# A change to a kernel

A Trainium2 kernel in raw Bass. Each change is traced through the code before it is run; then its result is given, and at the end why.

## The inputs

From the reference program:

~~~python
D_MODEL = 1024
BATCH = 1
SEQ = 256
DEPTH = 2
D_CONV = 256
CONV_WIDTH = 3
D_SSM = 256
SSM_GROUP = 16
N_SSM_GROUPS = D_SSM // SSM_GROUP
SSM_STATE = 64
DT_MIN = 1e-3
DT_MAX = 1e-1
N_Q_HEADS = 8
N_KV_HEADS = 2
HEAD_DIM = 64
D_ATTN = N_Q_HEADS * HEAD_DIM
D_KV = N_KV_HEADS * HEAD_DIM
WINDOW = 128
BLOCK = 128
N_BRANCH = 3
D_FF = 2816
ALPHA = (2 * DEPTH) ** 0.25
BETA = (8 * DEPTH) ** -0.25
LN_EPS = 1e-5
D_IN = 3 * D_CONV + D_SSM + D_ATTN + 2 * D_KV + N_BRANCH * D_MODEL
kernel_name = 'hybrid_gated_conv_s5_swa_macaron_deepnorm'
~~~

The reference program's inputs, by name, type and shape:

~~~text
x: float32 [1, 256, 1024]
ffn1_w_gate: float32 [2, 1024, 2816]
ffn1_w_up: float32 [2, 1024, 2816]
ffn1_w_down: float32 [2, 2816, 1024]
ln1_g: float32 [2, 1024]
ln1_b: float32 [2, 1024]
w_in: float32 [2, 1024, 4864]
conv_w: float32 [2, 3, 256]
conv_b: float32 [2, 256]
ssm_a_re: float32 [2, 16, 64]
ssm_a_im: float32 [2, 16, 64]
ssm_log_dt: float32 [2, 16]
ssm_b_re: float32 [2, 16, 64, 16]
ssm_b_im: float32 [2, 16, 64, 16]
ssm_c_re: float32 [2, 16, 16, 64]
ssm_c_im: float32 [2, 16, 16, 64]
ssm_d: float32 [2, 256]
ssm_w_glu: float32 [2, 256, 256]
attn_sinks: float32 [2, 8]
w_br_conv: float32 [2, 256, 1024]
w_br_ssm: float32 [2, 256, 1024]
w_br_attn: float32 [2, 512, 1024]
w_out: float32 [2, 1024, 1024]
ln2_g: float32 [2, 1024]
ln2_b: float32 [2, 1024]
ffn2_w_gate: float32 [2, 1024, 2816]
ffn2_w_up: float32 [2, 1024, 2816]
ffn2_w_down: float32 [2, 2816, 1024]
ln3_g: float32 [2, 1024]
ln3_b: float32 [2, 1024]
~~~

## The kernel

This version passes the check below. Parts that the changes do not touch are left out, as marked.

~~~python
import math
from contextlib import ExitStack
import concourse.bass as bass
from concourse import mybir
F32 = mybir.dt.float32
F32R = mybir.dt.float32r
BF16 = mybir.dt.bfloat16
ALU = mybir.AluOpType
ACT = mybir.ActivationFunctionType
AX = mybir.AxisListType
P = 128
DEPTH, D, SEQ, DFF = 2, 1024, 256, 2816
KC = D // P
NT = SEQ // P
ALPHA = (2 * DEPTH) ** 0.25
EPS = 1e-5
UPPER_FIRST = (4, 5, 6, 7, 0, 1, 2, 3)
PAIRS = ((4, 5), (6, 7), (0, 1), (2, 3))
SLOTS = 3
CHUNK = 2048
STEPS = DFF // 256
FFN_CHUNKS = 3 * STEPS
PROJ_CHUNKS = 19
MIX_CHUNKS = PROJ_CHUNKS + 8
LAYER_CHUNKS = 2 * FFN_CHUNKS + MIX_CHUNKS
MIX0 = FFN_CHUNKS
FFN0 = (0, FFN_CHUNKS + MIX_CHUNKS)
KV, GS, QA, QB, UU, CC, HH, BB, GT, PAIR0 = range(10)
# ... lines 29 to 34 left out
HD, HEADS = 64, 8
# ... lines 36 to 42 left out
DMAS = [1] * LAYER_CHUNKS
# ... lines 44 to 50 left out
LANDED = [16 * sum(DMAS[_j] for _j in range(_k % SLOTS, _k + 1, SLOTS)) for _k in range(LAYER_CHUNKS)]
LANDED_LAYER = [16 * sum(DMAS[_s::SLOTS]) for _s in range(SLOTS)]
# ... lines 53 to 55 left out
    def __init__(self, sem, layer, before=0, unit=1):
        self.sem, self.layer, self.before, self.unit = sem, layer, before, unit
    def at(self, l, n):
        return l * (self.layer * self.unit) + (n + self.before) * self.unit
class Chain:
    def __init__(self):
        self.n = 0
    def next(self):
        self.n += 1
        return self.n
def trunk(nc, x, ffn1_w_gate, ffn1_w_up, ffn1_w_down, ln1_g, ln1_b, w_in, conv_w, conv_b,
# ... lines 67 to 70 left out
    with ctx:
# ... lines 72 to 80 left out
        raw = [sb(f"raw{s}", [P, CHUNK]) for s in range(SLOTS)]
        w_hi = [sb(f"w_hi{s}", [P, CHUNK], F32R) for s in range(SLOTS)]
        w_lo = [sb(f"w_lo{s}", [P, CHUNK], F32R) for s in range(SLOTS)]
        xT = sb("xT", [P, KC, 2, SEQ], F32R)
        xtok = sb("xtok", [P, NT, D])
        gates, xTf, gb = overlay(
            [("gates", [P, 6, NT, 512], F32)],
            [("xTf", [P, KC, SEQ], F32), ("gb", [P, 2, D], F32)])
        probsT_first = gates[:, 5, :, :].rearrange("p t (h n) -> p (t h) n", n=P)
        probsT, rows_hi, rows_lo = overlay(
# ... lines 91 to 96 stand in the diff
            [("b_blk", [P, 2, STATE_TILES, 32], F32),
             ("c_in", [P, 2, 2, 2, HD], F32)])
        bT, y_cs = overlay([("bT", [P, 2, 2, P], F32)], [("y_cs", [P, 4, 2, SEQ], F32R)])
        td, act, hid = overlay([("td", [P, 2, 2, SEQ], F32)], [("act", [P, 2, SEQ], F32), ("hid", [P, 2, SEQ], F32)])
        qT, cv_c, cv_h = overlay([("qT", [P, 4, SEQ], F32)], [("cv_c", [P, 2, SEQ], F32), ("cv_h", [P, 2, SEQ], F32)])
        hid_blocks = qT[:, 0:2, :].rearrange("p a n -> p (a n)")
        hid_turned = qT[:, 2:4, :].rearrange("p a n -> p (a n)")
        hid_by_row = hid_turned.rearrange("p (a b j) -> p b a j", a=4, b=4)
        kz = sb("kz", [P, 2, SEQ])
        vz = sb("vz", [P, 2, 2, P])
# ... lines 107 to 113 left out
        rot_c, rot_s, first_w_hi, first_w_lo = overlay(
# ... lines 115 to 120 left out
        k_tok = sw[:, 0, 0, :, 0:P]
        zero_b, uT = overlay([("zero_b", [P, 512], BF16)], [("uT", [P, 2, SEQ], F32)])
        cT = sb("cT", [P, STATE_TILES, 2, 32])
        cv_b, w_glu = overlay([("cv_b", [P, 2, SEQ], F32)], [("w_glu", [P, 2, 256], F32)])
        cv_z = sb("cv_z", [P, 2, SEQ + 2])
        ln_rows = tp[:, 0].rearrange("p a t -> p (a t)")[0:N_LN, 0:P]
        small_rows = tp[:, 1].rearrange("p a t -> p (a t)")[0:N_SMALL, 0:P]
        dt_rows = tp[:, 1].rearrange("p a t -> p (a t)")[ROW_DT:ROW_DT + 16, P:P + 2]
        lnT = sb("lnT", [P, 6, DEPTH, KC])
# ... lines 130 to 136 stand in the diff
        cw_cur = sb("cw_cur", [P, 3, 2])
        cb_cur = sb("cb_cur", [P, 2])
        d_cur = sb("d_cur", [P, 2])
        ident = sb("ident", [P, P])
        mhalf = sb("mhalf", [P, 1])
        warm = sb("warm", [P, 1])
        ps = ctx.enter_context(nc.psum_tensor("ps", [P, 8, 512], F32))
        hid_dram = nc.dram_tensor("hid_dram", (4, 32, 4, P), F32, kind="Internal").ap()
        acc = ps[:, 0:4, :].rearrange("p (t h) n -> p t h n", t=NT)
        def sem(name):
            return ctx.enter_context(nc.semaphore(name))
# ... lines 148 to 153 left out
        landed = [sem(f"landed{s}") for s in range(SLOTS)]
# ... lines 155 to 158 left out
        consts_made = sem("consts_made")
# ... lines 160 to 162 left out
        hi_made = Events(sem("hi_made"), LAYER_CHUNKS)
        lo_made = Events(sem("lo_made"), LAYER_CHUNKS, before=SLOTS)
        used = Events(sem("used"), LAYER_CHUNKS, before=SLOTS)
        half_used = Events(sem("half_used"), 2)
        silu_made = Events(sem("silu_made"), 2 * (STEPS + 1))
        h_made = Events(sem("h_made"), 2 * (STEPS + 1))
        hT_done = Events(sem("hT_done"), 2 * 2)
        blocks_made = Events(sem("blocks_made"), 2 * (STEPS - 1))
        blocks_out = Events(sem("blocks_out"), 2 * (STEPS - 1), unit=64)
        h_turned = Events(sem("h_turned"), 2 * (STEPS - 1), unit=16)
        h_hi = Events(sem("h_hi"), 2 * (STEPS + 1))
        h_lo = Events(sem("h_lo"), 2 * (STEPS + 1))
# ... lines 175 to 177 left out
        xn_made = Events(sem("xn_made"), 3 * 4)
        tp_made = Events(sem("tp_made"), 3 * NT, before=NT)
        tp_upper = Events(sem("tp_upper"), 3 * NT, before=NT)
        xTf_dve = Events(sem("xTf_dve"), 3 * 2)
        xTf_act = Events(sem("xTf_act"), 3 * 6)
# ... lines 183 to 189 stand in the diff
        state_act = Events(sem("state_act"), 4)
        state_dve = Events(sem("state_dve"), 2)
        coef_made = Events(sem("coef_made"), 2)
        cur_made = Events(sem("cur_made"), 1)
        bblk_made = Events(sem("bblk_made"), 1)
# ... lines 195 to 199 left out
        proj_read = Events(sem("proj_read"), PROJ_CHUNKS)
# ... lines 201 to 236 left out
        dve_chain, pool_chain = sem("dve_chain"), sem("pool_chain")
        def cols(slot):
            return slot[:, :].rearrange("p (c n) -> p c n", c=KC)
        def wide(slot):
            return slot[:, :].rearrange("p (c n) -> p c n", c=2)
# ... lines 242 to 245 left out
        def _(sp):
            first = [w[0].rearrange("(c p) n -> p c n", p=P) for w in (ffn1_w_gate, ffn1_w_up)]
# ... lines 248 to 268 left out
            def gate_up(w_gate, w_up, l, upper, c0):
                def parts(r):
# ... lines 271 to 279 left out
            def turn_hidden(l, n):
                sp.wait_ge(blocks_made.sem, blocks_made.at(l, n))
                for a in range(4):
                    sp.dma_start(hid_dram.rearrange("g i a r -> a i g r")[a],
                                 hid_blocks[32 * a:32 * a + 32, :].rearrange("i (g r) -> i g r", g=4)
                                 ).then_inc(blocks_out.sem, 16)
                sp.wait_ge(blocks_out.sem, blocks_out.at(l, n))
                sp.dma_start(hid_turned, hid_dram.rearrange("g i a r -> (g i) (a r)")).then_inc(h_turned.sem, 16)
            def load_ffn(l, f, w_gate, w_up, w_down, small, after_steps, before_last):
# ... lines 289 to 304 left out
                def step(i):
                    load(l, k0 + i * 3 - 1, gate_up(w_gate, w_up, l, 1, i * 256), 2)
                    turn_hidden(l, f * (STEPS - 1) + i - 1)
                    load(l, k0 + i * 3, gate_up(w_gate, w_up, l, 0, i * 256), 0)
                    load(l, k0 + i * 3 + 1, rows(w_down, l, i * 256 - 256), 1)
# ... lines 310 to 317 left out
            def q_columns(l, a):
                def parts(r):
# ... lines 320 to 328 left out
            def first_columns(l, upper):
                def parts(r):
# ... lines 331 to 334 left out
            def attn_columns(l, half):
                def parts(r):
# ... lines 337 to 341 left out
            def conv_ssm_columns(l, half):
                def parts(r):
# ... lines 344 to 414 left out
        def _(pe):
            mm = nc.tensor.matmul
            def take(l, k):
                pe.wait_ge(lo_made.sem, lo_made.at(l, k + 1))
# ... lines 419 to 438 left out
            def by_token(t, c, hi, lo, o):
                h, w, tok = cols(hi)[:, c, :], cols(lo)[:, c, :], slice(t * P, t * P + P)
# ... lines 441 to 443 left out
            def gate_up(hi, lo, t, c, bank):
                h, w = paired(hi)[:, c % 4, :], paired(lo)[:, c % 4, :]
                o, tok = ps[:, bank, :], slice(t * P, t * P + P)
# ... lines 447 to 449 left out
            def first_gate_up(l, norm, t, p):
                pe.wait_ge(x_lo.sem, x_lo.at(l, 8 * norm + 4 * t + p + 1))
                hi, lo = (first_w_hi, first_w_lo) if p < 2 else (w_hi[0], w_lo[0])
# ... lines 453 to 456 left out
            def accumulate(slot, buf, start=False, stop=False, tiles=range(NT), halves=((0, 1),), between=None):
                h, w = wide(w_hi[slot]), wide(w_lo[slot])
                for t in tiles:
                    for half in halves:
                        for c in range(2):
                            tok = slice(t * P, t * P + P)
                            for left, right, first in ((rows_hi, h, True), (rows_hi, w, False), (rows_lo, h, False)):
                                for n in half:
                                    last = mm(acc[:, t, n, :], left[:, buf, c, tok], right[:, c, n * 512:n * 512 + 512],
                                              start=start and first and c == 0,
                                              stop=stop and left is rows_lo and c == 1, skip_group_check=True)
                            if between and c == 0:
                                between()
                        if half == (0,):
                            last.then_inc(acc_done.sem, 1)
                return last
# ... lines 473 to 494 left out
            def gate_up_of_input():
# ... lines 496 to 529 left out
                last.then_inc(used.sem, 1)
                pe.wait_ge(second_lo.sem, second_lo.at(0, 0))
                for upper in range(2):
                    if upper:
                        take(0, 1)
                    for t in range(NT):
                        pe.wait_ge(x_lo.sem, 6 + 2 * t)
                        for c in (2 * upper, 2 * upper + 1):
                            last = gate_up(w_hi[0], w_lo[0], t, c, t)
                last.then_inc(used.sem, 1)
            def third_of_input():
                pe.wait_ge(third_lo, 1)
                for part in range(2):
                    if part:
                        take(0, 2)
                    for t in range(NT):
# ... lines 546 to 551 stand in the diff
                    gate_up_of_input()
                else:
                    gate_up_by_token(l, f, norm)
                def half(slot, upper):
                    for t in range(NT):
                        for c in range(4 * upper, 4 * upper + 4):
                            last = gate_up(w_hi[slot], w_lo[slot], t, c, 4 + t)
                        if t == 0:
                            first_tile = last
                    last.then_inc(used.sem, 1)
                    return first_tile
                def turn_hidden(n, t, bank):
                    pe.wait_ge(h_made.sem, h_made.at(l, n))
                    for m in range(2):
                        at = m * SEQ + t * P
                        last = nc.tensor.transpose(ps[:, bank, at:at + P], hid[:, m, t * P:t * P + P], ident[:, :])
                    last.then_inc(hT_done.sem, 1)
                def step(i):
                    pe.wait_ge(h_made.sem, h_made.at(l, s0 + i))
                    take(l, k0 + i * 3 - 1)
                    half(2, 1)
                    take(l, k0 + i * 3)
                    return half(0, 0)
                def down(i):
                    take(l, k0 + i * 3 + 1)
                    pe.wait_ge(h_lo.sem, h_lo.at(l, s0 + i))
# ... lines 578 to 581 left out
                    nc.tensor.transpose(ps[:, 7, P:P + N_SMALL], small_rows, ident[0:N_SMALL, 0:N_SMALL]
                                        ).then_inc(pro_tp, 1)
                else:
                    take(l, k0 + 2)
                    half(2, 1)
                take(l, k0 + 3)
# ... lines 588 to 597 stand in the diff
                accumulate(1, 0, tiles=(0,))
                turn_hidden(s0 + STEPS + 1, 1, 7)
                take(l, k0 + FFN_CHUNKS - 1)
                pe.wait_ge(h_lo.sem, h_lo.at(l, s0 + STEPS))
                accumulate(2, 1, stop=True, tiles=(0,), halves=((0,), (1,))).then_inc(acc_done.sem, 1)
                accumulate(1, 0, tiles=(1,)).then_inc(used.sem, 1)
                pe.wait_ge(h_lo.sem, h_lo.at(l, s0 + STEPS + 1))
                accumulate(2, 1, stop=True, tiles=(1,), halves=((0,),), between=turn)
                accumulate(2, 1, stop=True, tiles=(1,), halves=((1,),)).then_inc(used.sem, 1)
            for l in range(DEPTH):
                ffn(l, 0, -1, lambda: transposes(l, 0, 0))
                def first_products(t, p):
                    pe.wait_ge(x_lo.sem, x_lo.at(l, 4 * t + p + 1))
                    hi, lo = (kv_w_hi, kv_w_lo) if p < 2 else (w_hi[0], w_lo[0])
                    for c in PAIRS[p]:
                        last = gate_up(hi, lo, t, c, t)
                    if t and p % 2:
                        last.then_inc(used.sem, 1)
# ... lines 616 to 633 left out
                def halves(k):
                    take(l, MIX0 + k)
                    project_halves((MIX0 + k) % SLOTS, HALF_BANKS[k])
                def chunk(k):
                    take(l, MIX0 + k)
                    if k > HH:
                        pe.wait_ge(proj_read.sem, proj_read.at(l, k - 1))
# ... lines 641 to 643 left out
                def gate_by_token():
                    take(l, MIX0 + GT)
                    pe.wait_ge(proj_read.sem, proj_read.at(l, GT - 1))
# ... lines 647 to 650 left out
                    last.then_inc(used.sem, 1)
# ... lines 652 to 765 left out
                def branch(half, y, kc, yc, bank, slot):
                    h, w = paired(w_hi[slot]), paired(w_lo[slot])
                    for t in range(NT):
                        o, tok = ps[:, bank + t, :], slice(t * P, t * P + P)
                        for c in kc:
                            left = y[:, c - kc[0] + yc]
# ... lines 772 to 791 left out
                def states_out(half):
# ... lines 793 to 797 left out
                    branch(half, y_cs, range(2, 4), 2, 4, (MIX0 + CONV_SSM[half]) % SLOTS).then_inc(used.sem, 1)
# ... lines 799 to 822 left out
                output(0).then_inc(used.sem, 1)
                output(1, (0,))
                turn_sums(1)
                output(1, (1,)).then_inc(used.sem, 1)
                output(2, (0,))
                output(3, (0,), ((0,), (1,))).then_inc(acc_done.sem, 1)
                output(2, (1,)).then_inc(used.sem, 1)
                output(3, (1,), ((0,),), lambda: transposes(l, 1, 0))
                output(3, (1,), ((1,),)).then_inc(used.sem, 1)
                ffn(l, 1, 1, lambda: transposes(l, 2, 0) if l < DEPTH - 1 else None)
        @block.scalar
        def _(sc_):
            act_ = nc.scalar.activation
            def split(l, k, slot=None, land=None, after=None):
                s = k % SLOTS if slot is None else slot
                n = LANDED[k] if land is None else land
                sc_.wait_ge(landed[s], l * LANDED_LAYER[s] + n)
                sc_.wait_ge(used.sem, used.at(l, (k - SLOTS if after is None else after) + 1))
                nc.scalar.copy(w_hi[s][:, :], raw[s][:, :]).then_inc(hi_made.sem, 1)
            def split_halves(l, stage):
                k = K0[stage] + 1
                sc_.wait_ge(landed[1], l * LANDED_LAYER[1] + LANDED[k])
                sc_.wait_ge(used.sem, used.at(l, k - 1 - SLOTS + 1))
                for n, made in ((slice(0, CHUNK // 2), second_hi), (slice(CHUNK // 2, CHUNK), hi_made)):
                    nc.scalar.copy(w_hi[0][:, n], raw[1][:, n]).then_inc(made.sem, 1)
            def split_first(l, stage):
                sc_.wait_ge(landed[0], l * LANDED_LAYER[0] + LANDED[K0[stage]])
                if stage == 1:
                    sc_.wait_ge(bblk_made.sem, bblk_made.at(l, 1))
                hi = kv_w_hi if stage == 1 else first_w_hi
                nc.scalar.copy(hi[:, :], raw[0][:, :]).then_inc(hi_made.sem, 1)
            def silu(l, n, pair, bank=4, tiles=slice(0, NT)):
# ... lines 855 to 863 stand in the diff
                tok = slice(t * P, t * P + P)
                nc.scalar.copy(rows_hi[:, 1, :, tok], ps[:, bank, :].rearrange("p (m t) -> p m t", m=2)[:, :, tok]
                               ).then_inc(h_hi.sem, 1)
            def discretise(l):
                sc_.wait_ge(in_made.sem, in_made.at(l, 1))
# ... lines 869 to 873 left out
                act_(sc[:, 3, :], sc[:, 2, :], ACT.Sin, scale=0.5).then_inc(state_act.sem, 1)
            def ffn(l, f, following=None):
                k0, s0, b0 = FFN0[f], f * (STEPS + 1), f * (STEPS - 1)
                def pair(k):
                    return used.sem, used.at(l, k + 1)
                if l == 0 and f == 0:
                    sc_.wait_ge(landed[2], LANDED[2])
                    nc.scalar.copy(w_hi[2][:, 0:CHUNK // 2], raw[2][:, 0:CHUNK // 2]).then_inc(third_hi, 1)
                    nc.scalar.copy(w_hi[2][:, CHUNK // 2:CHUNK], raw[2][:, CHUNK // 2:CHUNK]).then_inc(hi_made.sem, 1)
# ... lines 883 to 886 left out
                def step(i):
                    split(l, k0 + i * 3 + 1, 1, LANDED[k0 + 1] + i * 16)
                    hidden_hi(l, b0 + i)
                    split(l, k0 + i * 3 + 2, 2, LANDED[k0 + 2] + i * 32)
                    silu(l, s0 + i + 1, pair(k0 + i * 3))
                    split(l, k0 + i * 3 + 3, 0, LANDED[k0] + i * 32 + 32)
                step(1)
                if not f:
# ... lines 895 to 902 stand in the diff
                silu(l, s0 + STEPS, (half_used.sem, half_used.at(l, f + 1)), 4, slice(0, 1))
                silu(l, s0 + STEPS + 1, pair(k0 + FFN_CHUNKS - 3), 4, slice(1, 2))
                last_hidden_hi(l, 2 * f + 1, 0, 6)
                if following:
                    split_halves(*following)
                last_hidden_hi(l, 2 * f + 2, 1, 7)
            def x_split(ks, t):
                tok = slice(t * P, t * P + P)
                nc.scalar.copy(xT[:, ks, 0, tok], xTf[:, ks, tok]).then_inc(x_hi.sem, 1)
            def norm(l, norm_):
                def evacuate(t, p, n):
# ... lines 914 to 918 left out
                    sc_.wait_ge(xTf_act.sem, xTf_act.at(l, norm_ * 6 + n))
                    x_split(slice(PAIRS[p][0], PAIRS[p][1] + 1), t)
                sc_.wait_ge(tp_upper.sem, tp_upper.at(l, norm_ * NT + 1))
                evacuate(0, 0, 1)
                evacuate(0, 1, 2)
                sc_.wait_ge(tp_made.sem, tp_made.at(l, norm_ * NT + 1))
                evacuate(0, 2, 3)
                evacuate(0, 3, 4)
                sc_.wait_ge(tp_upper.sem, tp_upper.at(l, norm_ * NT + 2))
                evacuate(1, 0, 5)
                evacuate(1, 1, 6)
                for p in (2, 3):
                    sc_.wait_ge(xTf_dve.sem, xTf_dve.at(l, norm_ * 2 + p - 1))
                    x_split(slice(PAIRS[p][0], PAIRS[p][1] + 1), 1)
            def turn_input():
                def cast(t, upper):
                    made = tp_upper if upper else tp_made
                    ks, tok = (slice(4, KC) if upper else slice(0, 4)), slice(t * P, t * P + P)
# ... lines 937 to 943 left out
                for c in range(2):
                    nc.scalar.copy(paired(first_w_hi)[:, c, :], paired(raw[0])[:, c, :]).then_inc(first_hi, 1)
                cast(1, 1)
                sc_.wait_ge(landed[0], LANDED[0])
                nc.scalar.copy(paired(first_w_hi)[:, 2:4, :], paired(raw[0])[:, 2:4, :]).then_inc(hi_made.sem, 1)
# ... lines 949 to 951 left out
                nc.scalar.copy(w_hi[0][:, 0:CHUNK // 2], raw[1][:, 0:CHUNK // 2]).then_inc(second_hi.sem, 1)
                sc_.wait_ge(landed[1], LANDED[1])
                nc.scalar.copy(w_hi[0][:, CHUNK // 2:CHUNK], raw[1][:, CHUNK // 2:CHUNK]).then_inc(hi_made.sem, 1)
            for l in range(DEPTH):
# ... lines 956 to 959 left out
                def bank(k):
                    return ps[:, 4 + k % 2, :]
                def read(k, dst):
                    sc_.wait_ge(used.sem, used.at(l, MIX0 + k + 1))
                    if k in HALF_BANKS:
                        b = HALF_BANKS[k]
                        nc.scalar.copy(dst, ps[:, b:b + 2, 0:SEQ]).then_inc(proj_read.sem, 1)
                    else:
                        nc.scalar.copy(dst, bank(k).rearrange("p (m t) -> p m t", m=2)).then_inc(proj_read.sem, 1)
                def gate_first(k, src, dst):
                    sc_.wait_ge(used.sem, used.at(l, MIX0 + k + 1))
                    act_(dst, src, ACT.Sigmoid).then_inc(proj_read.sem, 1)
                def gate(p, t):
                    if t:
                        sc_.wait_ge(used.sem, used.at(l, MIX0 + PAIR0 + 2 * p + 2))
                    else:
                        sc_.wait_ge(tile_done.sem, tile_done.at(l, p + 1))
                    act_(gates[:, p + 1, t, :], ps[:, 5 - t, :], ACT.Sigmoid).then_inc(proj_read.sem, 1)
# ... lines 978 to 984 left out
                def normalise(S, blk):
                    for head in range(HEADS):
                        last = act_(S[:, head, :], S[:, head, :], ACT.Copy, scale=rden[:, blk, head:head + 1])
                    last.then_inc(probs_made.sem, 1)
                def probs_out(g):
                    sc_.wait_ge(pT_done.sem, pT_done.at(l, g + 1))
                    b = (6, 0, 2)[g]
                    held, i = (probsT_first, 0) if g == 2 else (probsT, 8 * g)
                    nc.scalar.copy(held[:, i:i + 8, :].rearrange("p i (h q) -> p h i q", h=2),
                                   ps[:, b:b + 2, :].rearrange("p h (i q) -> p h i q", i=8)).then_inc(pT_made.sem, 1)
                def attn_hi(n, blk):
                    sc_.wait_ge(pv_done.sem, pv_done.at(l, n))
# ... lines 997 to 1011 stand in the diff
                nc.scalar.copy(bT[:, :, :, :], b_ps)
                cT_ = cT[:, :, :, :].rearrange("p (u q) r n -> p u q r n", u=2)
                for h in range(2):
                    half, n = slice(HD * h, HD * h + HD), slice(16 * h, 16 * h + 16)
# ... lines 1016 to 1025 stand in the diff
                split(l, MIX0 + 6)
                read(UU, uT[:, :, :])
                split(l, MIX0 + 7)
                read(CC, cv_c[:, :, :])
                split(l, MIX0 + 8)
                states(0)
# ... lines 1032 to 1067 left out
                nc.scalar.copy(y_cs[:, 0:2, 0, :], cv_h[:, :, :]).then_inc(yc_hi.sem, 1)
# ... lines 1069 to 1081 left out
                nc.scalar.copy(y_cs[:, 2:4, 0, :], td[:, 1]).then_inc(ys_hi.sem, 1)
                split(l, MIX0 + 21)
                def sum_hi_(j):
# ... lines 1085 to 1087 left out
                    bank = (0, 1, 6, 7)[j]
# ... lines 1089 to 1106 left out
        def _(pool):
            links = Chain()
# ... lines 1109 to 1128 left out
            for l in range(DEPTH):
                pool.wait_ge(cur_made.sem, cur_made.at(l, 1))
                n = 1
                while n < SEQ:
                    k = min(STATE_TILES, 512 // n)
                    for t in range(0, STATE_TILES, k):
# ... lines 1135 to 1140 left out
                        tt(t0, c, cn, ALU.mult).then_inc(pool_chain, 1)
                        pool.wait_ge(pool_chain, links.next())
                        tt(t1, s, sn, ALU.mult).then_inc(pool_chain, 1)
                        pool.wait_ge(pool_chain, links.next())
                        tt(rot_c[:, tl, n:2 * n], t0, t1, ALU.subtract).then_inc(pool_chain, 1)
                        pool.wait_ge(pool_chain, links.next())
                        tt(t0, s, cn, ALU.mult).then_inc(pool_chain, 1)
                        pool.wait_ge(pool_chain, links.next())
                        tt(t1, c, sn, ALU.mult).then_inc(pool_chain, 1)
                        pool.wait_ge(pool_chain, links.next())
                        tt(rot_s[:, tl, n:2 * n], t0, t1, ALU.add).then_inc(pool_chain, 1)
                        pool.wait_ge(pool_chain, links.next())
# ... lines 1153 to 1155 left out
                pool.wait_ge(proj_read.sem, proj_read.at(l, HH + 1))
                tt(cv_z[:, :, 2:SEQ + 2], cv_c[:, :, :], cv_h[:, :, :], ALU.mult).then_inc(cz_made.sem, 1)
# ... lines 1158 to 1160 left out
        def _(dve):
            links = Chain()
            tt, ts, stt = nc.vector.tensor_tensor, nc.vector.tensor_scalar, nc.vector.scalar_tensor_tensor
            copy = nc.vector.tensor_copy
            def f32(t):
                return t.bitcast(F32)
            def rest(l, k, slot=None):
                s = k % SLOTS if slot is None else slot
                dve.wait_ge(hi_made.sem, hi_made.at(l, k + 1))
                tt(w_lo[s][:, :], raw[s][:, :], f32(w_hi[s][:, :]), ALU.subtract).then_inc(lo_made.sem, 1)
            def rest_halves(l, stage):
                k = K0[stage] + 1
                def half(lower):
                    if lower:
                        dve.wait_ge(hi_made.sem, hi_made.at(l, k + 1))
# ... lines 1176 to 1178 left out
                    tt(w_lo[0][:, n], raw[1][:, n], f32(w_hi[0][:, n]), ALU.subtract).then_inc(made.sem, 1)
                return half
            def rest_first(l, stage, between=None):
                dve.wait_ge(hi_made.sem, hi_made.at(l, K0[stage] + 1))
                hi, lo = (kv_w_hi, kv_w_lo) if stage == 1 else (first_w_hi, first_w_lo)
# ... lines 1184 to 1187 left out
                last.then_inc(lo_made.sem, 1)
            def hidden(l, n, bank=4, tiles=slice(0, NT)):
                dve.wait_ge(silu_made.sem, silu_made.at(l, n))
                tt(hid[:, :, :].rearrange("p m (t n) -> p t m n", t=NT)[:, tiles],
                   act[:, tiles, :].rearrange("p t (m n) -> p t m n", m=2),
                   ps[:, bank + tiles.start:bank + tiles.stop, 256:512].rearrange("p t (m n) -> p t m n", m=2), ALU.mult
                   ).then_inc(h_made.sem, 1)
            def blocks_turned(l, n):
                dve.wait_ge(h_made.sem, h_made.at(l, n))
# ... lines 1197 to 1206 stand in the diff
                tok = slice(t * P, t * P + P)
                tt(rows_lo[:, 1, :, tok], ps[:, bank, :].rearrange("p (m t) -> p m t", m=2)[:, :, tok],
                   f32(rows_hi[:, 1, :, tok]), ALU.subtract).then_inc(h_lo.sem, 1)
            def ffn(l, f, early=None, late=None, second_step=None, following=None):
                k0, s0 = FFN0[f], f * (STEPS + 1)
# ... lines 1212 to 1220 left out
                def step(i):
                    rest(l, k0 + i * 3 + 1, 1)
                    hidden_lo(l, s0 + i)
                    rest(l, k0 + i * 3 + 2, 2)
                    hidden(l, s0 + 1 + i)
                    blocks_turned(l, s0 + 1 + i)
                    rest(l, k0 + i * 3 + 3, 0)
                step(1)
                if early:
                    early()
                if second_step:
                    step(2)
                    second_step()
                with dve.Fori(3 if second_step else 2, STEPS - 1) as i:
# ... lines 1235 to 1242 stand in the diff
                    hidden(l, s0 + STEPS + 1, 4, slice(1, 2))
                    last_hidden_lo(l, s0 + STEPS, 0, 6)
                if following:
                    rest_first(*following, last_tiles)
                    second = rest_halves(*following)
# ... lines 1248 to 1251 left out
                return lambda: last_hidden_lo(l, s0 + STEPS + 1, 1, 7)
            def x_rest(l, norm_, t, p):
                dve.wait_ge(x_hi.sem, x_hi.at(l, norm_ * 8 + 4 * t + p + 1))
                ks, tok = slice(PAIRS[p][0], PAIRS[p][1] + 1), slice(t * P, t * P + P)
                tt(xT[:, ks, 1, tok], xTf[:, ks, tok], f32(xT[:, ks, 0, tok]), ALU.subtract).then_inc(x_lo.sem, 1)
            def norm(l, norm_, k, scale, second=None, final=False, gap=None):
                def residual(t, ns):
                    at = slice(512 * ns.start, 512 * ns.stop)
# ... lines 1260 to 1284 stand in the diff
                    if between:
                        between()
                    if h:
                        dve.wait_ge(res_made.sem, res_made.at(l, norm_ * NT + t + 1))
                    else:
                        dve.wait_ge(dve_chain, links.next())
                def acc(n):
# ... lines 1292 to 1316 stand in the diff
                    residual_stats(1, 0, acc(3))
                    stats(1, 0)
                    ahead(1)
                    residual_stats(1, 1, last_used)
                    stats(1, 1).then_inc(dve_chain, 1)
                    ahead(2)
                    deviation(1)
                    ahead(3)
                else:
                    residual_stats(1, 0, acc(3))
                    stats(1, 0)
                    ahead(0)
                    residual_stats(1, 1, last_used)
                    ahead(1)
                    stats(1, 1).then_inc(dve_chain, 1)
# ... lines 1332 to 1344 stand in the diff
                    for c in PAIRS[p]:
                        last = ts(xTf[:, c, P:2 * P], ps[:, 4, c * P:c * P + P],
                                  ln_cur[:, 2 * (norm_ % 3), c:c + 1], ln_cur[:, 2 * (norm_ % 3) + 1, c:c + 1],
                                  ALU.mult, ALU.add)
                    last.then_inc(xTf_dve.sem, 1)
                    x_rest(l, norm_, 1, p - 2)
                x_rest(l, norm_, 1, 2)
                x_rest(l, norm_, 1, 3)
            def turn_input():
                def low(t, upper, n):
                    ks, tok = (slice(4, KC) if upper else slice(0, 4)), slice(t * P, t * P + P)
                    dve.wait_ge(x_hi.sem, n)
                    tt(xT[:, ks, 1, tok], ps[:, 6 - 2 * t + upper, :].rearrange("p (c n) -> p c n", c=4),
                       f32(xT[:, ks, 0, tok]), ALU.subtract).then_inc(x_lo.sem, 2)
# ... lines 1359 to 1366 left out
                dve.wait_ge(hi_made.sem, hi_made.at(0, 1))
                low_first(2).then_inc(first_lo, 1)
                low_first(3).then_inc(lo_made.sem, 1)
# ... lines 1370 to 1374 left out
            def third_of_input():
                for n, made, then in ((slice(0, CHUNK // 2), (third_hi, 1), third_lo),
                                      (slice(CHUNK // 2, CHUNK), (hi_made.sem, hi_made.at(0, 3)), lo_made.sem)):
                    dve.wait_ge(*made)
                    tt(w_lo[2][:, n], raw[2][:, n], f32(w_hi[2][:, n]), ALU.subtract).then_inc(then, 1)
# ... lines 1380 to 1385 left out
            def vectors():
                dve.wait_ge(pro_tp, 1)
                copy(lnT[:, :, :, :].rearrange("p n l c -> p (n l c)"), ps[:, 7, 0:N_LN])
                copy(smallT[:, :], ps[:, 7, P:P + N_SMALL]).then_inc(pro_small, 1)
                dve.wait_ge(pro_small, 1)
            def scaled_back(l, norm_):
                dve.wait_ge(gb_landed.sem, gb_landed.at(l, 2 * norm_ + 2))
                dve.wait_ge(tp_made.sem, tp_made.at(l, norm_ * NT + NT))
                gain, shift = (gb[:, n, :].rearrange("p (o d) -> p o d", o=1).to_broadcast([P, NT, D]) for n in (0, 1))
                tt(xtok[:, :, :], xtok[:, :, :], gain, ALU.mult).then_inc(dve_chain, 1)
                dve.wait_ge(dve_chain, links.next())
                tt(xtok[:, :, :], xtok[:, :, :], shift, ALU.add).then_inc(x_made.sem, 1)
            for l in range(DEPTH):
# ... lines 1399 to 1410 left out
                def discretise():
                    lr, li = in_cur[:, 0, :], in_cur[:, 1, :]
                    mag, cos, sin, coef_r, coef_i = (st_cur[:, n, :] for n in range(5))
                    def after(instruction):
# ... lines 1415 to 1508 left out
                def attn_rest(n, blk):
                    dve.wait_ge(ya_hi.sem, ya_hi.at(l, n))
                    tok = slice(blk * P, blk * P + P)
                    tt(y_attn[:, :, 1, tok], ps[:, 3, :].rearrange("p (m q) -> p m q", m=4),
                       f32(y_attn[:, :, 0, tok]), ALU.subtract).then_inc(ya_lo.sem, 1)
                def gated(n, b, half, done):
                    dve.wait_ge(*done)
                    g = gates[:, 2 * b + half, :, :]
                    bank = (6, 4, 2)[b]
# ... lines 1518 to 1524 left out
                def sum_rest(j):
                    dve.wait_ge(sum_hi.sem, sum_hi.at(l, j + 1))
                    bank = (0, 1, 6, 7)[j]
                    tt(rows_lo[:, j % 2], ps[:, bank, :].rearrange("p (m t) -> p m t", m=2), f32(rows_hi[:, j % 2]),
                       ALU.subtract).then_inc(sum_lo.sem, 1)
                def lo(k):
# ... lines 1531 to 1663 left out
~~~

## The check

Each version is built for the chip and then run in the instruction-level simulator with its race detector on. The run must end, and the outputs must be finite and agree with the reference within bounds. A version can fail by a data race, a semaphore race, a deadlock, NaN or inf, wrong values, a read of memory that it has not written, or a refusal by the build. The simulator fills memory that was never written with NaN and refuses most reads of bytes that still belong to an earlier tile.

## Change 1, to the kernel above

~~~diff
--- before.py
+++ after.py
@@ -91,6 +91,8 @@
             [("probsT", [P, 2 * HEADS, P], F32)],
             [("rows_hi", [P, 2, 2, SEQ], F32R), ("rows_lo", [P, 2, 2, SEQ], F32R)])
         S1, y_attn = overlay([("S1", [P, HEADS, 2 * P], F32)], [("y_attn", [P, 4, 2, SEQ], F32R)])
+        spare_rows = y_attn[:, :, :, :].rearrange("p m a t -> p (m a t)")
+        spare_hi, spare_lo = (spare_rows[:, n * 512:n * 512 + 512].rearrange("p (m t) -> p m t", m=2) for n in range(2))
         b_in = S1[:, 0, :].rearrange("p (r t c) -> p r t c", r=2, t=STATE_TILES)
         S0, b_blk, c_in = overlay(
             [("S0", [P, HEADS, P], F32)],
@@ -130,7 +132,7 @@
         smallT = sb("smallT", [P, N_SMALL])
         sc, bnst, mv, veps, rstd = overlay(
             [("sc", [P, 7, STATE_TILES], F32)],
-            [("bnst", [P, NT, 2, 6], F32), ("mv", [P, NT, 2], F32), ("veps", [P, NT], F32), ("rstd", [P, NT], F32)])
+            [("bnst", [P, 5, 6], F32), ("mv", [P, NT, 2], F32), ("veps", [P, NT], F32), ("rstd", [P, NT], F32)])
         ln_cur = sb("ln_cur", [P, 6, KC])
         in_cur = sb("in_cur", [P, 3, STATE_TILES])
         st_cur = sb("st_cur", [P, 5, STATE_TILES])
@@ -183,7 +185,7 @@
         x_hi = Events(sem("x_hi"), 3 * 8, before=8)
         x_lo = Events(sem("x_lo"), 3 * 8, before=8)
         x_made = Events(sem("x_made"), 3)
-        out_made, dev_made = sem("out_made"), sem("dev_made")
+        out_made, dev_made, quarter_done = sem("out_made"), sem("dev_made"), sem("quarter_done")
         acc_done = Events(sem("acc_done"), 3 * 3)
         second_hi, second_lo = Events(sem("second_hi"), 3, before=1), Events(sem("second_lo"), 3, before=1)
         in_made = Events(sem("in_made"), 1)
@@ -546,6 +548,44 @@
                         for c in (4 + 2 * part, 5 + 2 * part):
                             last = gate_up(w_hi[2], w_lo[2], t, c, 4 + t)
                 last.then_inc(used.sem, 1)
+            def last_steps(k0, s0, step, down, turn_hidden):
+                def products(t, at, left, right, stop=False):
+                    (left_hi, left_lo), (h, w) = left, (wide(r) for r in right)
+                    first = at.start % 512
+                    o = ps[:, 2 * t + at.start // 512, first:first + at.stop - at.start]
+                    tok = slice(t * P, t * P + P)
+                    for c in range(2):
+                        mm(o, left_hi[:, c, tok], h[:, c, at], start=False, stop=False, skip_group_check=True)
+                        mm(o, left_hi[:, c, tok], w[:, c, at], start=False, stop=False, skip_group_check=True)
+                        last = mm(o, left_lo[:, c, tok], h[:, c, at], start=False, stop=stop and c == 1,
+                                  skip_group_check=True)
+                    return last
+                ninth = (rows_hi[:, 0], rows_lo[:, 0]), (w_hi[1], w_lo[1])
+                tenth = (spare_hi, spare_lo), (first_w_hi, first_w_lo)
+                eleventh = (rows_hi[:, 1], rows_lo[:, 1]), (w_hi[2], w_lo[2])
+                halves = slice(0, 512), slice(512, 1024)
+                l = DEPTH - 1
+                step(STEPS - 2)
+                down(STEPS - 2)
+                accumulate(1, 0, tiles=(0,)).then_inc(used.sem, 1)
+                step(STEPS - 1).then_inc(half_used.sem, 1)
+                turn_hidden(s0 + STEPS, 0, 6)
+                down(STEPS - 1)
+                for at in halves:
+                    products(0, at, *tenth)
+                turn_hidden(s0 + STEPS + 1, 1, 7)
+                take(l, k0 + FFN_CHUNKS - 1)
+                pe.wait_ge(h_lo.sem, h_lo.at(l, s0 + STEPS))
+                for at in halves:
+                    products(0, at, *eleventh, stop=True).then_inc(acc_done.sem, 1)
+                products(1, halves[0], *ninth)
+                products(1, halves[0], *tenth)
+                pe.wait_ge(h_lo.sem, h_lo.at(l, s0 + STEPS + 1))
+                products(1, halves[0], *eleventh, stop=True).then_inc(acc_done.sem, 1)
+                products(1, halves[1], *ninth)
+                products(1, halves[1], *tenth).then_inc(used.sem, 1)
+                products(1, slice(512, 768), *eleventh, stop=True).then_inc(quarter_done, 1)
+                products(1, slice(768, 1024), *eleventh, stop=True).then_inc(used.sem, 1)
             def ffn(l, f, norm, turn):
                 k0, s0 = FFN0[f], f * (STEPS + 1)
                 if l == 0 and f == 0:
@@ -588,10 +628,14 @@
                 half(0, 0)
                 down(1)
                 accumulate(1, 0, start=True).then_inc(used.sem, 1)
-                with pe.Fori(2, STEPS - 1) as i:
+                final = l == DEPTH - 1 and f == 1
+                with pe.Fori(2, STEPS - 2 if final else STEPS - 1) as i:
                     step(i)
                     down(i)
                     accumulate(1, 0).then_inc(used.sem, 1)
+                if final:
+                    last_steps(k0, s0, step, down, turn_hidden)
+                    return
                 step(STEPS - 1).then_inc(half_used.sem, 1)
                 turn_hidden(s0 + STEPS, 0, 6)
                 down(STEPS - 1)
@@ -855,9 +899,12 @@
                 sc_.wait_ge(*pair)
                 act_(act[:, tiles, :], ps[:, bank + tiles.start:bank + tiles.stop, 0:256], ACT.Silu
                      ).then_inc(silu_made.sem, 1)
-            def hidden_hi(l, n):
+            def split_tenth(k):
+                sc_.wait_ge(landed[1], (DEPTH - 1) * LANDED_LAYER[1] + LANDED[k])
+                nc.scalar.copy(first_w_hi[:, :], raw[1][:, :]).then_inc(hi_made.sem, 1)
+            def hidden_hi(l, n, spare=False):
                 sc_.wait_ge(h_turned.sem, h_turned.at(l, n))
-                nc.scalar.copy(rows_hi[:, 0].rearrange("p m (t a j) -> p (m t) a j", t=NT, a=4), hid_by_row
+                nc.scalar.copy((spare_hi if spare else rows_hi[:, 0]).rearrange("p m (t a j) -> p (m t) a j", t=NT, a=4), hid_by_row
                                ).then_inc(h_hi.sem, 1)
             def last_hidden_hi(l, n, t, bank):
                 sc_.wait_ge(hT_done.sem, hT_done.at(l, n))
@@ -895,8 +942,12 @@
                     discretise(l)
                 with sc_.Fori(2, STEPS - 1) as i:
                     step(i)
-                split(l, k0 + FFN_CHUNKS - 2)
-                hidden_hi(l, b0 + STEPS - 1)
+                final = l == DEPTH - 1 and f == 1
+                if final:
+                    split_tenth(k0 + FFN_CHUNKS - 2)
+                else:
+                    split(l, k0 + FFN_CHUNKS - 2)
+                hidden_hi(l, b0 + STEPS - 1, final)
                 split(l, k0 + FFN_CHUNKS - 1)
                 if following:
                     split_first(*following)
@@ -997,15 +1048,6 @@
                     nc.scalar.copy(y_attn[:, :, 0, blk * P:blk * P + P], ps[:, 3, :].rearrange("p (m q) -> p m q", m=4)
                                    ).then_inc(ya_hi.sem, 1)
                 split(l, MIX0 + 2)
-                split(l, MIX0 + 3, after=MIX0 + 1)
-                if l == 0:
-                    sc_.wait_ge(consts_made, 1)
-                sc_.wait_ge(used.sem, used.at(l, MIX0 + GS + 1))
-                kv = ps[:, 0:2, 0:SEQ]
-                nc.scalar.copy(k_tok, kv[:, :, 0:P])
-                nc.scalar.copy(vz[:, :, 0, 0:HD], kv[:, :, P:P + HD])
-                nc.scalar.copy(vz[:, :, 1, HD:P], kv[:, :, P + HD:2 * P]).then_inc(proj_read.sem, 1)
-                gate_first(GS, ps[:, 0:2, SEQ:2 * SEQ], gates[:, 0, :, 0:SEQ])
                 sc_.wait_ge(bcT_done.sem, bcT_done.at(l, 1))
                 b_ps = ps[:, 6, :].rearrange("p (u r s) -> p u r s", u=2, r=2)
                 c_ps = ps[:, 7, :].rearrange("p (u r q h c) -> p u r q h c", u=2, r=2, q=4, h=2)
@@ -1016,10 +1058,19 @@
                     nc.scalar.copy(cT_[half, :, :, 0, n], c_ps[half, :, 0, :, h, :])
                     last = nc.scalar.mul(cT_[half, :, :, 1, n], c_ps[half, :, 1, :, h, :], -1.0)
                 last.then_inc(bcT_made.sem, 1)
+                split(l, MIX0 + 3, after=MIX0 + 1)
+                if l == 0:
+                    sc_.wait_ge(consts_made, 1)
+                sc_.wait_ge(used.sem, used.at(l, MIX0 + GS + 1))
+                kv = ps[:, 0:2, 0:SEQ]
+                nc.scalar.copy(k_tok, kv[:, :, 0:P])
+                nc.scalar.copy(vz[:, :, 0, 0:HD], kv[:, :, P:P + HD])
+                nc.scalar.copy(vz[:, :, 1, HD:P], kv[:, :, P + HD:2 * P]).then_inc(proj_read.sem, 1)
+                gate_first(GS, ps[:, 0:2, SEQ:2 * SEQ], gates[:, 0, :, 0:SEQ])
+                split(l, MIX0 + 4)
                 sc_.wait_ge(kT_done.sem, kT_done.at(l, 1))
                 nc.scalar.copy(kz[0:HD, 0, :], ps[0:HD, 0, 0:SEQ])
                 nc.scalar.copy(kz[HD:P, 1, :], ps[HD:P, 0, 0:SEQ]).then_inc(kz_made.sem, 1)
-                split(l, MIX0 + 4)
                 read(QA, qT[:, 0:2, :])
                 split(l, MIX0 + 5)
                 read(QB, qT[:, 2:4, :])
@@ -1197,10 +1248,14 @@
                 nc.vector.transpose(hid_blocks.rearrange("p (g b j) -> p g b j", g=4, b=4),
                                     hid[:, :, :].rearrange("p m (t g j) -> p g (m t) j", t=NT, g=4)
                                     ).then_inc(blocks_made.sem, 1)
-            def hidden_lo(l, n):
+            def rest_tenth(l, k):
+                dve.wait_ge(hi_made.sem, hi_made.at(l, k + 1))
+                tt(first_w_lo[:, :], raw[1][:, :], f32(first_w_hi[:, :]), ALU.subtract).then_inc(lo_made.sem, 1)
+            def hidden_lo(l, n, spare=False):
                 dve.wait_ge(h_hi.sem, h_hi.at(l, n))
-                tt(rows_lo[:, 0].rearrange("p m (t a j) -> p (m t) a j", t=NT, a=4), hid_by_row,
-                   f32(rows_hi[:, 0]).rearrange("p m (t a j) -> p (m t) a j", t=NT, a=4), ALU.subtract
+                hi, lo = (spare_hi, spare_lo) if spare else (rows_hi[:, 0], rows_lo[:, 0])
+                tt(lo.rearrange("p m (t a j) -> p (m t) a j", t=NT, a=4), hid_by_row,
+                   f32(hi).rearrange("p m (t a j) -> p (m t) a j", t=NT, a=4), ALU.subtract
                    ).then_inc(h_lo.sem, 1)
             def last_hidden_lo(l, n, t, bank):
                 dve.wait_ge(h_hi.sem, h_hi.at(l, n))
@@ -1235,8 +1290,12 @@
                     step(i)
                 if late:
                     late()
-                rest(l, k0 + FFN_CHUNKS - 2)
-                hidden_lo(l, s0 + STEPS - 1)
+                final = l == DEPTH - 1 and f == 1
+                if final:
+                    rest_tenth(l, k0 + FFN_CHUNKS - 2)
+                else:
+                    rest(l, k0 + FFN_CHUNKS - 2)
+                hidden_lo(l, s0 + STEPS - 1, final)
                 rest(l, k0 + FFN_CHUNKS - 1)
                 hidden(l, s0 + STEPS, 4, slice(0, 1))
                 def last_tiles():
@@ -1260,25 +1319,33 @@
                     return stt(xtok[:, t, at], xtok[:, t, at], ALPHA / scale,
                                ps[:, 2 * t + ns.start:2 * t + ns.stop, :].rearrange("p b n -> p (b n)"), ALU.mult, ALU.add)
                 def stats(t, h):
-                    return nc.vector.bn_stats(bnst[:, t, h, :], xtok[:, t, h * 512:h * 512 + 512])
+                    return nc.vector.bn_stats(bnst[:, 2 * t + h, :], xtok[:, t, h * 512:h * 512 + 512])
                 def deviation(t):
                     dve.wait_ge(dve_chain, links.next())
                     dve.sem_inc(carried, 1)
-                    nc.vector.bn_aggr(mv[:, t, :], bnst[:, t, :, :]).then_inc(dve_chain, 1)
+                    nc.vector.bn_aggr(mv[:, t, :], bnst[:, 2 * t:(5 if final and t else 2 * t + 2), :]).then_inc(dve_chain, 1)
                     dve.wait_ge(dve_chain, links.next())
                     ts(veps[:, t:t + 1], mv[:, t, 1:2], EPS / scale ** 2, None, ALU.add).then_inc(var_made.sem, 1)
                 def normalise(t, at):
                     dve.wait_ge(rstd_made.sem, rstd_made.at(l, norm_ * NT + t + 1))
                     ts(xtok[:, t, at], xtok[:, t, at], mv[:, t, 0:1], rstd[:, t:t + 1], ALU.subtract, ALU.mult
                        ).then_inc(xn_made.sem, 1)
-                def centred(t):
-                    stt(xtok[:, t, :], xtok[:, t, :], mv[:, t, 0:1], gb[:, 0, :], ALU.subtract, ALU.mult
-                        ).then_inc(dev_made, 1)
-                    dve.wait_ge(dev_made, t + 1)
+                def centred(t, parts):
+                    for at in parts:
+                        stt(xtok[:, t, at], xtok[:, t, at], mv[:, t, 0:1], gb[:, 0, at], ALU.subtract, ALU.mult
+                            ).then_inc(dev_made, 1)
+                    dve.wait_ge(dev_made, 2 * t + 1)
                     dve.wait_ge(rstd_made.sem, rstd_made.at(l, norm_ * NT + t + 1))
                 def finished(t, at):
                     stt(xtok[:, t, at], xtok[:, t, at], rstd[:, t:t + 1], gb[:, 1, at], ALU.mult, ALU.add
                         ).then_inc(out_made, 1)
+                def last_quarter(q, wait):
+                    wait()
+                    at = slice(512 + 256 * q, 768 + 256 * q)
+                    stt(xtok[:, 1, at], xtok[:, 1, at], ALPHA / scale, ps[:, 3, 256 * q:256 * q + 256], ALU.mult, ALU.add
+                        ).then_inc(dve_chain, 1)
+                    dve.wait_ge(dve_chain, links.next())
+                    return nc.vector.bn_stats(bnst[:, 3 + q, :], xtok[:, 1, at])
                 def residual_stats(t, h, wait, between=None):
                     wait()
                     residual(t, slice(h, h + 1)).then_inc((res_made.sem if h else dve_chain), 1)
@@ -1292,25 +1359,36 @@
                     return lambda: dve.wait_ge(acc_done.sem, acc_done.at(l, 3 * norm_ + n))
                 def last_used():
                     dve.wait_ge(used.sem, used.at(l, k + 1))
+                if final:
+                    gap()
                 residual_stats(0, 0, acc(1))
                 stats(0, 0)
                 residual_stats(0, 1, acc(2))
                 stats(0, 1).then_inc(dve_chain, 1)
                 deviation(0)
-                if gap:
+                if gap and not final:
                     gap()
                 if second:
                     second(0)
                 if final:
                     dve.wait_ge(gb_landed.sem, gb_landed.at(DEPTH, 0))
-                    centred(0)
+                    centred(0, (slice(0, D),))
                     finished(0, slice(0, D))
+                    residual_stats(1, 0, acc(3))
+                    stats(1, 0)
+                    last_quarter(0, lambda: dve.wait_ge(quarter_done, 1))
+                    last_quarter(1, last_used).then_inc(dve_chain, 1)
+                    deviation(1)
+                    halves = slice(0, D // 2), slice(D // 2, D)
+                    centred(1, halves)
+                    for at in halves:
+                        finished(1, at)
+                    return
                 else:
                     normalise(0, slice(D // 2, D))
                     normalise(0, slice(0, D // 2))
                 def ahead(p):
-                    if not final:
-                        x_rest(l, norm_, 0, p)
+                    x_rest(l, norm_, 0, p)
                 if second is not None:
                     second(1)
                     ahead(0)
@@ -1332,13 +1410,8 @@
                     ahead(2)
                     deviation(1)
                     ahead(3)
-                if not final:
-                    normalise(1, slice(D // 2, D))
-                    normalise(1, slice(0, D // 2))
-                if final:
-                    centred(1)
-                    finished(1, slice(0, D // 2))
-                    finished(1, slice(D // 2, D))
+                normalise(1, slice(D // 2, D))
+                normalise(1, slice(0, D // 2))
             def turned(l, norm_):
                 dve.wait_ge(tp_made.sem, tp_made.at(l, norm_ * NT + 2))
                 for p in (2, 3):
~~~

### Trace

1. Hunks in order.
   - `spare_hi`, `spare_lo`: two 512-column views of `y_attn` (overlaid on `S1`).
   - `bnst` becomes `[P, 5, 6]`; semaphore `quarter_done` is added.
   - PE `last_steps` takes over the tail of the last FFN: banks 0 to 3, 6, 7; `used`, `half_used`, `acc_done`, `quarter_done`.
   - The PE loop for that FFN stops at `STEPS - 2`.
   - ACT: `split_tenth` into `first_w_hi`, `hidden_hi(..., spare)`; in the mixer the B/C copies move ahead of `split(l, MIX0 + 3, ...)`, and `split(l, MIX0 + 4)` ahead of the `kT_done` wait.
   - DVE: `rest_tenth` into `first_w_lo`, `hidden_lo(..., spare)`.
   - DVE `norm`: early `gap()`, split `centred`, `last_quarter`, flat `bnst` indices, and an early return.

2. Spare views. `y_attn` is `[P, 4, 2, SEQ]`, 2048 columns per partition. Columns 0:512 and 512:1024 each become `[P, 2, 256]`, which fits `p m (t a j)` like `rows_hi[:, 0]`. They are F32R, as PE's operands already are. Writers are `hidden_hi(l, b0 + STEPS - 1, final)` and `hidden_lo(l, s0 + STEPS - 1, final)`; PE reads after `down(STEPS - 1)` waits on `h_lo`. Earlier `y_attn` readers belong to the mixer, before this FFN's products in PE order. The writes precede the reads.

3. PE trips, STEPS = 11. The loop runs i = 2..8, and `down(8)` takes chunk 25. Then `step(9)` takes 26 and 27, `down(9)` 28, `step(10)` 29 and 30, `down(10)` 31, and the final take 32. Each chunk is taken once.

4. Does `used` keep its count of 33? After i = 8 there are 26 increments. `step(9)` adds two, `accumulate(1, 0, tiles=(0,))` one (29), `step(10)` two (31), `products(1, halves[1], *tenth)` one (32), the final product one (33). The number matches `FFN_CHUNKS`.

5. The 29th increment is early: tile 1 of the ninth block still needs `w_hi[1]`, `w_lo[1]` and `rows_*[:, 0]`. Who could overwrite them? Chunk 31 now goes to `first_w_hi[:, :]` and `first_w_lo[:, :]`, and its hidden rows go to the spare views. Chunk 32 goes through `split` into slot 2, waiting for `used.at(l, k - 3 + 1)`, chunk 29's use. The eleventh rows go to `rows_hi[:, 1]`. The ninth operands stay intact.

6. `split_tenth` drops the `used` wait. Its target `first_w_hi` was read by `first_gate_up` early in this FFN, and ACT passed `silu` waits on later `used` values in `step`. `rest_tenth` waits for `hi_made.at(l, k + 1)`, then increments `lo_made`, which `take` sees. Order of `hi_made` and `lo_made` is unchanged, one per chunk.

7. Deadlock at the tail? PE needs `h_lo` for tile 1 of the eleventh block. The printed lambda returned by DVE `ffn` does that work; if `gap` is that lambda (its call is left out), it now runs before the residuals. It waits on `h_hi`, hence on `hT_done`, which `turn_hidden(s0 + STEPS + 1, 1, 7)` raises after the tenth products of tile 0. That needs `h_made` and chunk 31 only, both produced earlier on DVE. No cycle appears.

8. `acc_done`: tile 0 gives two increments (banks 0 and 1), tile 1 one (bank 2). DVE waits `acc(1)`, `acc(2)`, `acc(3)`; three per norm matches `Events(sem("acc_done"), 3 * 3)`.

9. Statistics. `stats(0, h)` writes rows 0 and 1, `stats(1, 0)` row 2, `last_quarter` rows 3 and 4. `bnst[:, 2:5, :]` therefore reads written rows. The rows cover 512, 256 and 256 elements; how the aggregate weighs unequal counts the Trainium skill does not say, so that stays a small doubt. In the chain, each `stt` increments and is waited, and the last `bn_stats` increments before `deviation(1)` waits.

10. `centred`: tile 0 makes `dev_made` 1 and waits for 1. Tile 1 adds two and waits for 2 * 1 + 1 = 3. `out_made` still receives one plus two. `res_made` loses an increment at the very end; its only printed waiter is in `residual_stats`, no longer called there.

11. Moved mixer block. The B/C copies now wait for `bcT_done` before chunk MIX0+3 is split. The PE transposes that raise it are left out, so their order against that chunk cannot be traced. `split(l, MIX0 + 4)` needs the use of MIX0+1, already awaited by `used.at(l, MIX0 + GS + 1)`; per-chunk order holds.

12. PSUM in the last products. `products(1, slice(512, 768), ...)`: `at.start // 512` = 1, bank 2 * 1 + 1 = 3, columns 0:256. It increments `quarter_done`. Next in PE's queue is `products(1, slice(768, 1024), ...)`: again bank 3, columns 256:512, six matmuls, waiting for nothing.

13. DVE: `last_quarter(0, ...)` waits `quarter_done >= 1`, then runs `stt(... ps[:, 3, 256 * q:256 * q + 256] ...)` with q = 0, a read of bank 3, columns 0:256, all partitions. Is this read ordered with the six matmuls? PE's second product waits for no DVE semaphore, and DVE waits only for the first quarter. Neither direction is ordered. The bytes are disjoint, but the Trainium skill's PSUM page states that a TensorE write and a VectorE access to the same bank and quadrant collide even at disjoint columns, raising `PSUM_COLLISION` with mostly wrong read data.

14. Could timing keep them apart? The only thing able to delay DVE is its own work on bank 2 (`residual_stats(1, 0, acc(3))`, `stats(1, 0)`), while PE first runs the ninth and tenth products of bank 3 and the first quarter. DVE can be idle at `quarter_done` as PE starts the second quarter. The replaced tail gave whole banks: bank 2 through `acc_done`, bank 3 only after `last_used`. `last_quarter(1, last_used)` is ordered; q = 0 is not.

15. Weighing. Slots, counts, spare buffers and chains close on printed lines. The unseen `bcT_done` order and the unequal aggregate counts remain lesser doubts. The unordered DVE read and PE write in bank 3 are present on every schedule, and a bank conflict counts as a data race. The forecast is that the race detector reports bank 3 at the end of the last layer.

Verdict before the run: it fails with a data race (chance of passing: 23 in 100).

### Result

The version failed with a data race.

~~~text
PsumBankConflict: PSUM bank conflict (core 0): DVE READ(ps) and the earlier PE WRITE(ps) both use PSUM bank 3, partitions 0-31, and nothing orders them: the earlier instruction is PE instruction #5135 and engine DVE is only synchronized with PE instructions through #5129.
Prior Instruction I-4456 :  PE Matmult out=[dt.float32@ps_set+1792:[[4096, 128], [1, 256]]] in=[dt.float32r@w_hi2_set+1792:[[2048, 128], [1, 256]], dt.float32r@rows_lo_set+896:[[1024, 128], [1, 128]]] start_tensor_calc=False stop_tensor_calc=True tile_size=(128, 128) tile_position=(0, 0)  update:S[used]++1
Current Instruction I-6870 : DVE TensorScalarPtr wait:S[quarter_done]>=1 out=[dt.float32@xtok_set+1536:[[2048, 128], [1, 256]]] in=[dt.float32@xtok_set+1536:[[2048, 128], [1, 256]], 2.8284271247461903, dt.float32@ps_set+1536:[[4096, 128], [1, 256]]] op0=AluOpType.mult reverse0=False op1=AluOpType.add reverse1=False apply_transpose=False is_tensor_scalar_addr=False is_scalar_tensor_tensor=True is_tensor_tensor_scan=False negate_second_output=False  update:S[dve_chain]++1
~~~

## Trying a fix

Steps 12 to 14 found it: DVE's bank 3 read, wait `quarter_done` >= 1, is covered only through PE #5129, while #5135 writes columns 256:512. The repair sends the eleventh block's last quarter to bank 4, idle since `h_made.at(l, s0 + STEPS)`, and adds it afterwards.

~~~diff
--- before.py
+++ after.py
@@ -550,11 +550,11 @@
                 last.then_inc(used.sem, 1)
             def last_steps(k0, s0, step, down, turn_hidden):
-                def products(t, at, left, right, stop=False):
+                def products(t, at, left, right, stop=False, apart=False):
                     (left_hi, left_lo), (h, w) = left, (wide(r) for r in right)
                     first = at.start % 512
-                    o = ps[:, 2 * t + at.start // 512, first:first + at.stop - at.start]
+                    o = ps[:, 4, 0:256] if apart else ps[:, 2 * t + at.start // 512, first:first + at.stop - at.start]
                     tok = slice(t * P, t * P + P)
                     for c in range(2):
-                        mm(o, left_hi[:, c, tok], h[:, c, at], start=False, stop=False, skip_group_check=True)
+                        mm(o, left_hi[:, c, tok], h[:, c, at], start=apart and c == 0, stop=False, skip_group_check=True)
                         mm(o, left_hi[:, c, tok], w[:, c, at], start=False, stop=False, skip_group_check=True)
                         last = mm(o, left_lo[:, c, tok], h[:, c, at], start=False, stop=stop and c == 1,
@@ -584,7 +584,8 @@
                 products(1, halves[0], *eleventh, stop=True).then_inc(acc_done.sem, 1)
                 products(1, halves[1], *ninth)
-                products(1, halves[1], *tenth).then_inc(used.sem, 1)
+                products(1, slice(512, 768), *tenth)
+                products(1, slice(768, 1024), *tenth, stop=True).then_inc(used.sem, 1)
                 products(1, slice(512, 768), *eleventh, stop=True).then_inc(quarter_done, 1)
-                products(1, slice(768, 1024), *eleventh, stop=True).then_inc(used.sem, 1)
+                products(1, slice(768, 1024), *eleventh, stop=True, apart=True).then_inc(used.sem, 1)
             def ffn(l, f, norm, turn):
                 k0, s0 = FFN0[f], f * (STEPS + 1)
@@ -1343,6 +1344,9 @@
                     wait()
                     at = slice(512 + 256 * q, 768 + 256 * q)
-                    stt(xtok[:, 1, at], xtok[:, 1, at], ALPHA / scale, ps[:, 3, 256 * q:256 * q + 256], ALU.mult, ALU.add
-                        ).then_inc(dve_chain, 1)
+                    if q:
+                        last = stt(xtok[:, 1, at], xtok[:, 1, at], 1.0, ps[:, 4, 0:256], ALU.mult, ALU.add)
+                    else:
+                        last = residual(1, slice(1, 2))
+                    last.then_inc(dve_chain, 1)
                     dve.wait_ge(dve_chain, links.next())
                     return nc.vector.bn_stats(bnst[:, 3 + q, :], xtok[:, 1, at])
~~~

After `quarter_done` no matmul touches bank 3, so DVE may read all of it while PE fills bank 4. `turn_hidden(s0 + STEPS, 0, 6)` already orders PE after the ACT and DVE reads of bank 4. The `used` and `dve_chain` counts stay the same. The first product in bank 4 overwrites its old data. The remaining risk is a fault hidden behind the first one, chiefly how `bn_aggr` weighs rows of 512, 256 and 256 elements. Chance of passing: 84 in 100.

The patched version passed the check.

The run confirms the cure in the simulator; the patched version was not run on a chip. Bank 3 gets no PE write after `quarter_done`, and DVE still starts before PE's last product. The price is a second addition over columns 768:1024. Bank 5 would serve as well: `turn_hidden(s0 + STEPS + 1, 1, 7)` orders PE after its readers. How `bn_aggr` weighs the rows was not tested alone.

## Why change 1 failed

The rule that decides is the one in the printed message: a TensorE write and a VectorE read in one bank and quadrant are a bank conflict when nothing orders them, even at disjoint columns. The Trainium skill's PSUM page gives the ground: such a pair collides when the two overlap in time, raising `PSUM_COLLISION` with mostly wrong reads. A chip is exposed too (not run). Before the change, DVE read bank 3 only after `last_used`, which follows PE's last product.

The trace in hindsight. The forecast was right; steps 12 and 13 decided it, and their bank, columns and six matmuls recount correctly.

Two side remarks are false (steps 7 and 14). Step 7, "needs `h_made` and chunk 31 only": `down(STEPS - 1)` also waits for `h_lo.at(l, s0 + i)`. Step 14, "only thing able to delay DVE": `centred(0, ...)` and `finished(0, ...)` also precede it. Step 1's bank list for `last_steps` also leaves out banks 4 and 5, which its `step` calls write through `half`.

Step 4's 26 rests partly on left-out lines before the loop; steps 7 and 11 name left-out calls. The patched version keeps the unequal `bn_stats` rows and the moved B/C copies, so those doubts close for the simulator only.

To carry over. When a change signals part of a PSUM bank so that another engine can read it early, check whether TensorE still writes any other column of that bank and quadrant afterwards without waiting for that read; disjoint columns do not separate the two.
